# RMS-norm inverse root in the tail stage, moved to a per-token column form and spread back through PSUM

A Trainium2 kernel in raw Bass, reviewed for correctness before it was run.

## The reference

~~~python
import jax, jax.numpy as jnp
from jax import lax
import numpy as np
D_MODEL = 2048
BATCH = 1
SEQ = 512
DEPTH = 1
GRID_W = 64
CTX_LEN = 256
MLA_HEADS = 6
MLA_NOPE = 128
MLA_ROPE = 64
MLA_V = 128
MLA_Q_LORA = 512
MLA_KV_LORA = 256
ML_HEADS = 4
ML_DH = 192
ML_CHUNK = 64
ML_CONV = 3
NA_HEADS = 4
NA_DH = 128
NA_KR = 8
NA_KC = 16
D_FF = 256 * ((8 * D_MODEL // 3 + 255) // 256)
FFN_CONV = 3
ROPE_BASE = 10000.0
EPS = 1e-6
Q_BLOCK = 128
N_MOD = 6
MLA_W = MLA_HEADS * MLA_V
ML_W = ML_HEADS * ML_DH
NA_W = NA_HEADS * NA_DH
D_MIX = MLA_W + ML_W + NA_W
IN_SIZES = (MLA_Q_LORA, MLA_KV_LORA, MLA_ROPE, ML_W, ML_W, ML_W, ML_W, 2 * ML_HEADS, 2 * ML_HEADS, NA_W, NA_W, NA_W)
D_IN = sum(IN_SIZES)
IN_OFFSETS = tuple(sum(IN_SIZES[:i + 1]) for i in range(len(IN_SIZES) - 1))
kernel_name = 'hybrid_mla_mlstm_natten_convffn_dit'
def rmsnorm(x, g):
    xf = x.astype(jnp.float32)
    y = xf * lax.rsqrt(jnp.mean(xf * xf, axis=-1, keepdims=True) + EPS)
    return (y * g.astype(jnp.float32)).astype(x.dtype)
def dwconv(x, w, b):
    k = w.shape[0]
    pad = k // 2
    y = lax.conv_general_dilated(x, w[:, None, :].astype(x.dtype), (1,), [(pad, pad)],
                                 dimension_numbers=('NWC', 'WIO', 'NWC'), feature_group_count=x.shape[-1])
    return y + b
def axial_rope(n_tokens, dim):
    t = jnp.arange(n_tokens)
    row = (t // GRID_W).astype(jnp.float32)
    col = (t % GRID_W).astype(jnp.float32)
    n_freq = dim // 4
    inv = ROPE_BASE ** (-jnp.arange(n_freq, dtype=jnp.float32) / n_freq)
    ang = jnp.concatenate([row[:, None] * inv, col[:, None] * inv], axis=-1)
    return jnp.cos(ang), jnp.sin(ang)
def apply_rope(x, cos, sin):
    xp = x.astype(jnp.float32).reshape(x.shape[:-1] + (x.shape[-1] // 2, 2))
    x1, x2 = xp[..., 0], xp[..., 1]
    y = jnp.stack([x1 * cos - x2 * sin, x1 * sin + x2 * cos], axis=-1)
    return y.reshape(x.shape).astype(x.dtype)
def ada_mod(cond, w, b):
    return jnp.split(jax.nn.silu(cond) @ w + b, N_MOD, axis=-1)
def block_attention(q, k, v, scale):
    B, S, H, dq = q.shape
    dv = v.shape[-1]
    nb = S // Q_BLOCK
    qb = jnp.moveaxis(q.reshape(B, nb, Q_BLOCK, H, dq), 1, 0)
    def attend(qi):
        s = jnp.einsum('bqhd,bkhd->bhqk', qi, k).astype(jnp.float32) * scale
        p = jax.nn.softmax(s, axis=-1).astype(v.dtype)
        return jnp.einsum('bhqk,bkhd->bqhd', p, v)
    o = lax.map(attend, qb)
    return jnp.moveaxis(o, 0, 1).reshape(B, S, H * dv)
def mla_qkv(q_lat_in, kv_lat_in, k_rope_in, q_norm, kv_norm, w_uq, w_uk, w_uv, rope):
    B, S, _ = q_lat_in.shape
    q = (rmsnorm(q_lat_in, q_norm) @ w_uq).reshape(B, S, MLA_HEADS, MLA_NOPE + MLA_ROPE)
    c_kv = rmsnorm(kv_lat_in, kv_norm)
    k_nope = (c_kv @ w_uk).reshape(B, S, MLA_HEADS, MLA_NOPE)
    v = (c_kv @ w_uv).reshape(B, S, MLA_HEADS, MLA_V)
    q_nope, q_rope = q[..., :MLA_NOPE], q[..., MLA_NOPE:]
    k_rope = k_rope_in
    if rope is not None:
        cos, sin = rope
        q_rope = apply_rope(q_rope, cos[:, None, :], sin[:, None, :])
        k_rope = apply_rope(k_rope, cos, sin)
    k_rope = jnp.broadcast_to(k_rope[:, :, None, :], (B, S, MLA_HEADS, MLA_ROPE))
    return (jnp.concatenate([q_nope, q_rope], axis=-1), jnp.concatenate([k_nope, k_rope], axis=-1), v)
def mlstm_prepare(q_in, k_in, v_in, o_in, i_in, f_in, conv_w, conv_b, i_bias, f_bias):
    B, S, _ = q_in.shape
    qk = jax.nn.silu(dwconv(jnp.concatenate([q_in, k_in], axis=-1), conv_w, conv_b))
    def heads(a):
        return a.reshape(B, S, ML_HEADS, ML_DH).transpose(0, 2, 1, 3).astype(jnp.float32)
    def gates(a, bias):
        return (a.reshape(B, S, 2, ML_HEADS) + bias).astype(jnp.float32).transpose(2, 0, 3, 1)
    q = heads(qk[..., :ML_W])
    k = heads(qk[..., ML_W:]) * (ML_DH ** -0.5)
    v = heads(v_in)
    log_i = gates(i_in, i_bias)
    log_f = jax.nn.log_sigmoid(gates(f_in, f_bias))
    o = jax.nn.sigmoid(o_in)
    return q, k, v, log_i, log_f, o
def mlstm_scan(q, k, v, log_i, log_f, state):
    B, H, S, d = q.shape
    L = ML_CHUNK
    nc = S // L
    def chunks(a):
        return jnp.moveaxis(a.reshape((B, H, nc, L) + a.shape[3:]), 2, 0)
    lower = jnp.tril(jnp.ones((L, L), dtype=bool))
    def step(carry, inp):
        C, n, m = carry
        qc, kc, vc, li, lf = inp
        b = jnp.cumsum(lf, axis=-1)
        dmat = jnp.where(lower, b[..., :, None] - b[..., None, :] + li[..., None, :], -jnp.inf)
        g = b + m[..., None]
        m_t = jnp.maximum(g, dmat.max(axis=-1))
        w_loc = jnp.exp(dmat - m_t[..., None])
        w_st = jnp.exp(g - m_t)
        a = jnp.einsum('bhtd,bhsd->bhts', qc, kc) * w_loc
        num = w_st[..., None] * jnp.einsum('bhvd,bhtd->bhtv', C, qc) + jnp.einsum('bhts,bhsv->bhtv', a, vc)
        den = w_st * jnp.einsum('bhd,bhtd->bht', n, qc) + a.sum(axis=-1)
        h = num / jnp.maximum(jnp.abs(den), jnp.exp(-m_t))[..., None]
        b_end = b[..., -1]
        e_log = b_end[..., None] - b + li
        m_new = jnp.maximum(b_end + m, e_log.max(axis=-1))
        decay = jnp.exp(b_end + m - m_new)
        e = jnp.exp(e_log - m_new[..., None])
        C_new = decay[..., None, None] * C + jnp.einsum('bhs,bhsv,bhsd->bhvd', e, vc, kc)
        n_new = decay[..., None] * n + jnp.einsum('bhs,bhsd->bhd', e, kc)
        return (C_new, n_new, m_new), h
    state, h = lax.scan(step, state, (chunks(q), chunks(k), chunks(v), chunks(log_i), chunks(log_f)))
    return state, jnp.moveaxis(h, 0, 2).reshape(B, H, S, d)
def mlstm_bidirectional(ctx_in, lat_in):
    qc, kc, vc, lic, lfc, oc = ctx_in
    ql, kl, vl, lil, lfl, ol = lat_in
    B, H, _, d = ql.shape
    h_ctx = jnp.zeros_like(qc)
    h_lat = jnp.zeros_like(ql)
    for direction in range(2):
        if direction == 1:
            flip = lambda a: jnp.flip(a, axis=2)
        else:
            flip = lambda a: a
        init = (jnp.zeros((B, H, d, d), jnp.float32), jnp.zeros((B, H, d), jnp.float32), jnp.zeros((B, H), jnp.float32))
        st_ctx, hc = mlstm_scan(flip(qc), flip(kc), flip(vc), flip(lic[direction]), flip(lfc[direction]), init)
        _, hl = mlstm_scan(flip(ql), flip(kl), flip(vl), flip(lil[direction]), flip(lfl[direction]), st_ctx)
        h_ctx = h_ctx + flip(hc)
        h_lat = h_lat + flip(hl)
    def merge(h, o):
        return (h.transpose(0, 2, 1, 3).reshape(o.shape) * o).astype(o.dtype)
    return merge(h_ctx, oc), merge(h_lat, ol)
def neighbourhood_attention(q, k, v, k_ctx, v_ctx, rpb):
    B, S, H, d = q.shape
    rows = S // GRID_W
    kr = min(NA_KR, rows)
    kc = NA_KC
    scale = d ** -0.5
    qg = q.reshape(B, rows, GRID_W, H, d)
    kg = k.reshape(B, rows, GRID_W, H, d)
    vg = v.reshape(B, rows, GRID_W, H, d)
    cols = jnp.arange(GRID_W)
    col_idx = jnp.clip(cols - kc // 2, 0, GRID_W - kc)[:, None] + jnp.arange(kc)[None, :]
    dc = col_idx - cols[:, None] + (NA_KC - 1)
    n_loc = kr * kc
    def one_row(r):
        r0 = jnp.clip(r - kr // 2, 0, rows - kr)
        kn = lax.dynamic_slice_in_dim(kg, r0, kr, axis=1)[:, :, col_idx]
        vn = lax.dynamic_slice_in_dim(vg, r0, kr, axis=1)[:, :, col_idx]
        qr = lax.dynamic_index_in_dim(qg, r, axis=1, keepdims=False)
        dr = r0 + jnp.arange(kr) - r + (NA_KR - 1)
        bias = rpb[:, dr[None, :, None], dc[:, None, :]].astype(jnp.float32)
        s_loc = jnp.einsum('bqhd,brqchd->bhqrc', qr, kn).astype(jnp.float32) * scale + bias
        s_ctx = jnp.einsum('bqhd,bkhd->bhqk', qr, k_ctx).astype(jnp.float32) * scale
        s = jnp.concatenate([s_loc.reshape(B, H, GRID_W, n_loc), s_ctx], axis=-1)
        p = jax.nn.softmax(s, axis=-1).astype(v.dtype)
        p_loc = p[..., :n_loc].reshape(B, H, GRID_W, kr, kc)
        return (jnp.einsum('bhqrc,brqchd->bqhd', p_loc, vn)
                + jnp.einsum('bhqk,bkhd->bqhd', p[..., n_loc:], v_ctx))
    o = lax.map(one_row, jnp.arange(rows))
    return jnp.moveaxis(o, 0, 1).reshape(B, S, H * d)
def token_mixers(hn_ctx, hn_lat, w_in, mla_q_norm, mla_kv_norm, mla_w_uq, mla_w_uk, mla_w_uv,
                 ml_conv_w, ml_conv_b, ml_i_bias, ml_f_bias, na_rpb, w_out, rope, need_ctx_out):
    pc = jnp.split(hn_ctx @ w_in, IN_OFFSETS, axis=-1)
    pl = jnp.split(hn_lat @ w_in, IN_OFFSETS, axis=-1)
    mq_c, mk_c, mv_c = mla_qkv(pc[0], pc[1], pc[2], mla_q_norm, mla_kv_norm, mla_w_uq, mla_w_uk, mla_w_uv, None)
    mq_l, mk_l, mv_l = mla_qkv(pl[0], pl[1], pl[2], mla_q_norm, mla_kv_norm, mla_w_uq, mla_w_uk, mla_w_uv, rope)
    mla_scale = (MLA_NOPE + MLA_ROPE) ** -0.5
    mla_lat = block_attention(mq_l, jnp.concatenate([mk_c, mk_l], axis=1), jnp.concatenate([mv_c, mv_l], axis=1), mla_scale)
    ml_ctx, ml_lat = mlstm_bidirectional(
        mlstm_prepare(pc[3], pc[4], pc[5], pc[6], pc[7], pc[8], ml_conv_w, ml_conv_b, ml_i_bias, ml_f_bias),
        mlstm_prepare(pl[3], pl[4], pl[5], pl[6], pl[7], pl[8], ml_conv_w, ml_conv_b, ml_i_bias, ml_f_bias))
    def na_heads(a):
        return a.reshape(a.shape[0], a.shape[1], NA_HEADS, NA_DH)
    nq_c, nk_c, nv_c = na_heads(pc[9]), na_heads(pc[10]), na_heads(pc[11])
    na_lat = neighbourhood_attention(na_heads(pl[9]), na_heads(pl[10]), na_heads(pl[11]), nk_c, nv_c, na_rpb)
    out_lat = jnp.concatenate([mla_lat, ml_lat, na_lat], axis=-1) @ w_out
    if not need_ctx_out:
        return None, out_lat
    mla_ctx = block_attention(mq_c, mk_c, mv_c, mla_scale)
    na_ctx = block_attention(nq_c, nk_c, nv_c, NA_DH ** -0.5)
    out_ctx = jnp.concatenate([mla_ctx, ml_ctx, na_ctx], axis=-1) @ w_out
    return out_ctx, out_lat
def conv_ffn(hn, w_up, conv_w, conv_b, w_down):
    u = dwconv(hn @ w_up, conv_w, conv_b)
    gate, val = jnp.split(u, 2, axis=-1)
    return (jax.nn.silu(gate) * val) @ w_down
def setup_inputs(seed: int = 0) -> dict:
    key = jax.random.key(seed)
    ks = jax.random.split(key, 25)
    f32 = jnp.float32
    L = DEPTH
    def nrm(i, shape, scale):
        return jax.random.normal(ks[i], shape, f32) * scale
    return {
        'x': nrm(0, (BATCH, SEQ, D_MODEL), 1.0),
        'c': nrm(1, (BATCH, D_MODEL), 1.0),
        'ctx': nrm(2, (BATCH, CTX_LEN, D_MODEL), 1.0),
        'c_ctx': nrm(3, (D_MODEL,), 1.0),
        'ada_w': nrm(4, (L, D_MODEL, N_MOD * D_MODEL), 0.5 * D_MODEL ** -0.5),
        'ada_b': nrm(5, (L, N_MOD * D_MODEL), 0.02),
        'norm1_g': 1.0 + nrm(6, (L, D_MODEL), 0.02),
        'norm2_g': 1.0 + nrm(7, (L, D_MODEL), 0.02),
        'w_in': nrm(8, (L, D_MODEL, D_IN), D_MODEL ** -0.5),
        'mla_q_norm': 1.0 + nrm(9, (L, MLA_Q_LORA), 0.02),
        'mla_kv_norm': 1.0 + nrm(10, (L, MLA_KV_LORA), 0.02),
        'mla_w_uq': nrm(11, (L, MLA_Q_LORA, MLA_HEADS * (MLA_NOPE + MLA_ROPE)), MLA_Q_LORA ** -0.5),
        'mla_w_uk': nrm(12, (L, MLA_KV_LORA, MLA_HEADS * MLA_NOPE), MLA_KV_LORA ** -0.5),
        'mla_w_uv': nrm(13, (L, MLA_KV_LORA, MLA_HEADS * MLA_V), MLA_KV_LORA ** -0.5),
        'ml_conv_w': nrm(14, (L, ML_CONV, 2 * ML_W), ML_CONV ** -0.5),
        'ml_conv_b': nrm(15, (L, 2 * ML_W), 0.02),
        'ml_i_bias': nrm(16, (L, 2, ML_HEADS), 0.1),
        'ml_f_bias': jnp.linspace(3.0, 6.0, ML_HEADS, dtype=f32) + nrm(17, (L, 2, ML_HEADS), 0.1),
        'na_rpb': nrm(18, (L, NA_HEADS, 2 * NA_KR - 1, 2 * NA_KC - 1), 0.1),
        'w_out': nrm(19, (L, D_MIX, D_MODEL), D_MIX ** -0.5),
        'ffn_w_up': nrm(20, (L, D_MODEL, 2 * D_FF), D_MODEL ** -0.5),
        'ffn_conv_w': nrm(21, (L, FFN_CONV, 2 * D_FF), FFN_CONV ** -0.5),
        'ffn_conv_b': nrm(22, (L, 2 * D_FF), 0.02),
        'ffn_w_down': nrm(23, (L, D_FF, D_MODEL), D_FF ** -0.5),
        'final_norm_g': 1.0 + nrm(24, (D_MODEL,), 0.02),
    }
def reference(x, c, ctx, c_ctx, ada_w, ada_b, norm1_g, norm2_g, w_in, mla_q_norm, mla_kv_norm,
              mla_w_uq, mla_w_uk, mla_w_uv, ml_conv_w, ml_conv_b, ml_i_bias, ml_f_bias, na_rpb, w_out,
              ffn_w_up, ffn_conv_w, ffn_conv_b, ffn_w_down, final_norm_g):
    rope = axial_rope(x.shape[1], MLA_ROPE)
    h = x
    hc = ctx
    for l in range(DEPTH):
        last = l == DEPTH - 1
        sh1, sc1, g1, sh2, sc2, g2 = ada_mod(c[:, None, :], ada_w[l], ada_b[l])
        sh1c, sc1c, g1c, sh2c, sc2c, g2c = ada_mod(c_ctx[None, :], ada_w[l], ada_b[l])
        hn_lat = rmsnorm(h, norm1_g[l]) * (1.0 + sc1) + sh1
        hn_ctx = rmsnorm(hc, norm1_g[l]) * (1.0 + sc1c) + sh1c
        mix_ctx, mix_lat = token_mixers(hn_ctx, hn_lat, w_in[l], mla_q_norm[l], mla_kv_norm[l], mla_w_uq[l],
                                        mla_w_uk[l], mla_w_uv[l], ml_conv_w[l], ml_conv_b[l], ml_i_bias[l],
                                        ml_f_bias[l], na_rpb[l], w_out[l], rope, not last)
        h = h + g1 * mix_lat
        h = h + g2 * conv_ffn(rmsnorm(h, norm2_g[l]) * (1.0 + sc2) + sh2,
                              ffn_w_up[l], ffn_conv_w[l], ffn_conv_b[l], ffn_w_down[l])
        if not last:
            hc = hc + g1c * mix_ctx
            hc = hc + g2c * conv_ffn(rmsnorm(hc, norm2_g[l]) * (1.0 + sc2c) + sh2c,
                                     ffn_w_up[l], ffn_conv_w[l], ffn_conv_b[l], ffn_w_down[l])
    return rmsnorm(h, final_norm_g)
_drawn_inputs = setup_inputs
def setup_inputs(seed=0):
    import zlib
    import numpy as np
    out = dict(_drawn_inputs(seed))
    spreads = {}
    factors = {'ctx': 3.367,
     'ada_b': 2.983,
     'norm1_g': 8.0,
     'norm2_g': 8.0,
     'mla_q_norm': 8.0,
     'mla_kv_norm': 8.0,
     'mla_w_uq': 3.843,
     'mla_w_uk': 4.146,
     'ml_conv_w': 2.955,
     'ml_conv_b': 64.0,
     'ml_i_bias': 28.896,
     'na_rpb': 8.0,
     'ffn_conv_b': 8.0,
     'final_norm_g': 8.212}
    for name, (base, spread) in spreads.items():
        noise = np.random.default_rng([zlib.crc32(name.encode()), seed]).standard_normal(out[name].shape)
        drawn = base * np.exp(spread * noise) if base else spread * noise
        out[name] = __import__('jax').numpy.asarray(drawn.astype(out[name].dtype))
    for name, factor in factors.items():
        out[name] = (out[name] * factor).astype(out[name].dtype)
    return out
~~~

## The kernel before

This version passed the check below.

Parts that the change does not touch are left out, as marked.

~~~python
from contextlib import ExitStack
import concourse.bass as bass
from concourse import mybir
F32 = mybir.dt.float32
F32R = mybir.dt.float32r
ACT = mybir.ActivationFunctionType
ALU = mybir.AluOpType
AX_X = mybir.AxisListType.X
P = 128
DM, SEQ, CTX = 2048, 512, 256
TOK = SEQ + CTX
KT = DM // P
GRID_W = 64
ROWS = SEQ // GRID_W
MLA_H, NOPE, ROPE, MLA_V, Q_LORA, KV_LORA = 6, 128, 64, 128, 512, 256
ML_H, ML_D = 4, 192
ML_W = ML_H * ML_D
HALF = ML_D // 2
NA_H, NA_D, NA_KR, NA_KC = 4, 128, 8, 16
NA_W = NA_H * NA_D
DFF = 256 * ((8 * DM // 3 + 255) // 256)
FT = DFF // P
GROUPS = 4
GT = FT // GROUPS
MLA_SCALE = float(NOPE + ROPE) ** -0.5
NA_SCALE = float(NA_D) ** -0.5
ML_SCALE = float(ML_D) ** -0.5
EPS = 1e-6
NEG = -1e30
QT = SEQ // P
KEYT = TOK // P
RPB_W = 128
RPB_C0 = GRID_W - 1 - (NA_KC - 1)
SLAB_R = 2 * ROWS - 2
OFF = [0]
for _n in (Q_LORA, KV_LORA, ROPE, ML_W, ML_W, ML_W, ML_W, 2 * ML_H, 2 * ML_H, NA_W, NA_W, NA_W):
    OFF.append(OFF[-1] + _n)
O_QL, O_KV, O_KR, O_MQ, O_MK, O_MV, O_MO, O_I, O_F, O_NQ, O_NK, O_NV = OFF[:-1]
def _tiles(at, width):
    return [at + P * n for n in range(width // P)]
BOTH = _tiles(O_KV, KV_LORA) + [None] + _tiles(O_NK, NA_W) + _tiles(O_MK, ML_W) + _tiles(O_MV, ML_W) + _tiles(O_NV, NA_W)
LAT = _tiles(O_QL, Q_LORA) + _tiles(O_MQ, ML_W) + _tiles(O_MO, ML_W) + _tiles(O_NQ, NA_W)
IN_TILES = BOTH + LAT
NB, NI = len(BOTH), len(IN_TILES)
NFB = 4
FIRST = BOTH[:NFB] + LAT[:1]
LATER = BOTH[NFB:] + LAT[1:]
CONV = _tiles(O_MQ, ML_W) + _tiles(O_MK, ML_W)
VALS = _tiles(O_MV, ML_W) + _tiles(O_NV, NA_W)
V_COLS = P * len(VALS)
# ... lines 51 to 56 left out
KINDS = [kind_of(col) for col in LATER]
CONVS = [u for u, kind in enumerate(KINDS) if kind == "conv"]
VU = [u for u, kind in enumerate(KINDS) if kind == "value"]
def row_of(col):
    return P * IN_TILES.index(col)
R_KR = P * IN_TILES.index(None)
R_GATE = R_KR + ROPE
# ... lines 64 to 74 left out
GROUND = 210688
RING_F = 98304
T_W0 = 48768
T_X = 142976
def build_program(nc, A, out):
    outer = ExitStack()
    with outer:
        def sb(name, shape, dt=F32, ctx=outer):
            return ctx.enter_context(nc.sbuf_tensor(name, shape, dt))
        def ps(name, shape, ctx):
            return ctx.enter_context(nc.psum_tensor(name, shape, F32))
        def sem(name):
            return outer.enter_context(nc.semaphore(name))
        proj = nc.dram_tensor("proj", [NI * P, TOK], F32, kind="Internal").ap()
        mix = nc.dram_tensor("mix", [DM, SEQ], F32, kind="Internal").ap()
        vtok = nc.dram_tensor("vtok", [TOK, V_COLS], F32, kind="Internal").ap()
# ... lines 91 to 113 left out
        def front_sem(name):
            spent.append(front.enter_context(nc.semaphore(name)))
# ... lines 116 to 119 left out
def stage_front(nc, A, sb, ps, sem, pool_sem, proj, vtok, ones, eps, mod, bias_ada, g1col, g2col, gfcol, sc_ffn, lat):
    HB = KT // 2
    RING = 6
    NF = NFB + 1
    ORDER = (0, 2, 1, 3, 4)
    with ExitStack() as ctx:
# ... lines 126 to 200 left out
        REST = NI - NF
        PAIRS = REST // 2
        MID = (NB - NFB) // 2
# ... lines 204 to 211 left out
        with nc.Block() as block:
# ... lines 213 to 249 left out
            def _(pool):
                nc.gpsimd.memset(cs[:, :, :], 0.0).then_inc(const, 1)
                nc.gpsimd.memset(ones[:, :], 1.0).then_inc(const, 1)
                nc.gpsimd.memset(eps[:, :], EPS).then_inc(const, 1)
                pool.dma_start(g1col[:, :], A["norm1"]).then_inc(c_ld, 16)
                pool.dma_start(g2col[:, :], A["norm2"]).then_inc(c_ld, 16)
                pool.dma_start(gfcol[:, :], A["normf"]).then_inc(c_ld, 16)
                pool.dma_start(bias_ada[:, :], A["ada_b"]).then_inc(c_ld, 16)
                pool.dma_start(pick2[:, :], A["pick2"]).then_inc(c_ld, 16)
                pool.dma_start(ident2[:, :], A["ident"]).then_inc(c_ld, 16)
                pool.dma_start(lat["gq"][:, :], A["qn"]).then_inc(c_ld, 16)
                pool.dma_start(lat["gk"][:, :], A["kvn"]).then_inc(c_ld, 16)
# ... lines 262 to 289 left out
            def take(act, u):
# ... lines 291 to 293 left out
                if KINDS[u] == "conv":
# ... lines 295 to 297 left out
                    nc.scalar.activation(st[slot][:, 0:w], pt[s][:, 0:w], ACT.Identity, bias=cw[:, c, 3:4],
                                         scale=cw[:, c, 1:2]).then_inc(mid_ok, 1)
                else:
                    nc.scalar.activation(st[slot][:, 0:w], pt[s][:, 0:w], ACT.Sigmoid if KINDS[u] == "gate" else ACT.Copy
# ... lines 302 to 340 left out
            def _(act):
# ... lines 342 to 352 left out
                nc.scalar.activation(rstd[:, 0:SEQ], px[:, 0, :], ACT.Sqrt, bias=eps[:, 0:1],
                                     scale=1.0 / DM).then_inc(rt, 1)
                nc.scalar.activation(rstd[:, SEQ:TOK], px[:, 1, 0:CTX], ACT.Sqrt, bias=eps[:, 0:1],
                                     scale=1.0 / DM).then_inc(rt, 1)
                act.wait_ge(acc_ok, KT)
                for j in range(KT):
# ... lines 359 to 407 left out
            def _(dve):
                for k in range(KT):
                    dve.wait_ge(sq_ok, k + 1)
                    if k == 0:
                        nc.vector.tensor_copy(ssum, st[0][:, :]).then_inc(acc_ok, 1)
                    else:
                        dve.wait_ge(acc_ok, k)
                        nc.vector.tensor_tensor(ssum, ssum, st[k % 2][:, :], ALU.add).then_inc(acc_ok, 1)
                dve.wait_ge(rt, 1)
                nc.vector.reciprocal(rstd[:, 0:SEQ], rstd[:, 0:SEQ]).then_inc(rs, 1)
                dve.wait_ge(rt, 2)
                nc.vector.reciprocal(rstd[:, SEQ:TOK], rstd[:, SEQ:TOK]).then_inc(rs, 1)
                dve.wait_ge(rs, 2)
                def normed(k):
                    nc.vector.tensor_tensor(x32(k), x32(k), rstd, ALU.mult).then_inc(xn, 1)
                normed(0)
                dve.wait_ge(c_ld, 128)
# ... lines 425 to 510 left out
            def first_products(pe, k, part):
                pe.wait_ge(hl, k + 1)
                pe.wait_ge(wfl, k + 1)
                if k == 0:
                    pe.wait_ge(rt, 2)
                for e, t in tuple(enumerate(ORDER))[part]:
                    lat = pt[t][:, 0:SEQ] if t < 2 else px[:, t - 2, :]
# ... lines 518 to 549 left out
            def _(pe):
                pe.wait_ge(const, 3)
                pe.wait_ge(acc_ok, KT)
                nc.tensor.matmul(px[:, 0, :], ones[:, :], ssum[:, 0:SEQ], start=True, stop=True)
                nc.tensor.matmul(px[:, 1, 0:CTX], ones[:, :], ssum[:, SEQ:TOK], start=True, stop=True).then_inc(ss_mm, 1)
                pe.wait_ge(silu_ok, 1)
                for j in range(KT):
# ... lines 557 to 626 left out
SM_AT = 58368
ML_AT = 99840
RING_AT = ML_AT + 81920
WORK_AT = 47360
ARENA = 203776
NSM_AT = 80128
LOADED = (MLA_H * MLA_V + ML_W) // P
LOW_EARLY = 6
SLOTS_R = 5
ORDER_R = (4, 5, 0, 1, 2, 3)
def stage_mix(nc, A, sb, ps, sem, proj, vtok, mix, ones, eps, front, spent, lat, early):
    rrow = nc.dram_tensor("rrow", [2 * ML_H, KEYT, SEQ], F32, kind="Internal").ap()
    em = nc.dram_tensor("em", [2 * ML_H, SEQ], F32, kind="Internal").ap()
# ... lines 640 to 659 left out
def stage_mla(nc, A, arena, ps, sem, proj, ones, eps, ident, rqs, rows_st, front, spent, ml, lat):
# ... lines 661 to 663 left out
    QK, KK = Q_LORA // P, KV_LORA // P
    HD = NOPE + ROPE
    PAIR = MLA_H // 2
# ... lines 667 to 681 left out
    R = arena.at("l_r_rows", [36, KEYT, SEQ], 178816)
# ... lines 683 to 714 left out
    JOBS = [("qn", h) for h in range(MLA_H)] + [("qr", i) for i in range(PAIR)] + \
           [("kn", h) for h in range(MLA_H)] + [("v", n) for n in range(KEYT)]
    with ExitStack() as c2:
# ... lines 718 to 720 left out
        with nc.Block() as block:
            @block.sync
            def _(sp):
# ... lines 724 to 731 left out
                sp.dma_start(rope[:, :, :], A["rope"]).then_inc(r_ld, 16)
                sp.dma_start(ident[:, :], A["ident"]).then_inc(r_ld, 16)
                for s in spent:
                    sp.sem_clear(s)
# ... lines 736 to 757 left out
            def _(act):
# ... lines 759 to 761 left out
                for k in range(QK):
                    nc.scalar.activation(qg[:, k, :], ql[:, k, :], ACT.Copy, scale=gq[:, k:k + 1]).then_inc(qg_ok, 1)
                act.wait_ge(qg_ok, QK)
                nc.scalar.activation(ql[:, :, :], ql[:, :, :], ACT.Square).then_inc(sq_ok, 1)
                act.wait_ge(k_ld, 16)
                nc.scalar.activation(sqk[:, :, :], kl[:, :, :], ACT.Square).then_inc(sq_ok, 1)
                act.wait_ge(abs_ok, 1)
                nc.scalar.activation(E, E, ACT.Exp, scale=-1.0).then_inc(exp_ok, 1)
                act.wait_ge(onep_ok, 1)
                nc.scalar.activation(L, U1, ACT.Ln).then_inc(ln_ok, 1)
# ... lines 772 to 783 left out
                for j, (kind, n) in enumerate(JOBS):
                    if j == 2:
                        act.wait_ge(ss_ok, 1)
                        nc.scalar.activation(rqs[:, :], sum_ps[0][:, 0:QT], ACT.Sqrt, bias=eps[:, 0:1],
                                             scale=1.0 / Q_LORA).then_inc(rt, 1)
                        act.wait_ge(ss_ok, 2)
                        nc.scalar.activation(rk[:, :], sum_ps[1][:, 0:TOK], ACT.Sqrt, bias=eps[:, 0:1],
                                             scale=1.0 / KV_LORA).then_inc(rt, 1)
                    if kind != "qr":
                        read(j)
                act.wait_ge(m_ok, 1)
                nc.scalar.activation(emr[0:4, :], M[0:4, CTX:TOK], ACT.Exp, scale=-1.0).then_inc(em_ok, 1)
                nc.scalar.activation(emr[32:36, :], M[32:36, CTX:TOK][:, ::-1], ACT.Exp, scale=-1.0).then_inc(em_ok, 1)
            @block.vector
            def _(dve):
# ... lines 799 to 821 left out
                then(nc.vector.scalar_tensor_tensor(L, GF, 0.0, L, ALU.min, ALU.subtract))
                dve.wait_ge(rt, 1)
                nc.vector.reciprocal(rqs[:, :], rqs[:, :]).then_inc(rs, 1)
                dve.wait_ge(rs, 1)
                nc.vector.tensor_scalar(rqs[:, :], rqs[:, :], MLA_SCALE, None, ALU.mult).then_inc(rs, 1)
                dve.wait_ge(rt, 2)
                nc.vector.reciprocal(rk[:, :], rk[:, :]).then_inc(rs, 1)
                dve.wait_ge(rs, 3)
                for n in range(KK):
                    nc.vector.scalar_tensor_tensor(kl[:, n, :], kl[:, n, :], gk[:, n:n + 1], rk[:, :], ALU.mult,
# ... lines 832 to 881 left out
            def _(pe):
                for j, (kind, n) in enumerate(JOBS):
                    if j == 2:
                        pe.wait_ge(sq_ok, 1)
                        for t in range(QT):
                            for k in range(QK):
                                mm = nc.tensor.matmul(sum_ps[0][:, t:t + 1], ql[:, k, t * P:(t + 1) * P], ones[:, 0:1],
                                                      start=(k == 0), stop=(k == QK - 1), skip_group_check=True)
                        mm.then_inc(ss_ok, 1)
                        pe.wait_ge(sq_ok, 2)
                        for k in range(KK):
                            flags = dict(start=(k == 0), stop=(k == KK - 1))
                            nc.tensor.matmul(sum_ps[1][:, 0:SEQ], ones[:, :], sqk[:, k, 0:SEQ], **flags)
                            mm = nc.tensor.matmul(sum_ps[1][:, SEQ:TOK], ones[:, :], sqk[:, k, SEQ:TOK], **flags)
                        mm.then_inc(ss_ok, 1)
                    if j >= 2:
                        pe.wait_ge(ev[j % 2], j // 2)
# ... lines 899 to 932 left out
    return q_n, q_r, k_n, k_r, v
def stage_heads(nc, A, arena, ps, sem, proj, vtok, mix, ident, rqs, rows_st, mla, ml, na, early):
    with ExitStack() as ctx:
        banks = ps("m_banks", [P, 8, SEQ], ctx)
# ... lines 937 to 1095 left out
def softmax(nc, arena, at, sem, tag, heads, score, v, scale, bias, ident, lag, s_ps, t_ps, o_ps):
    D = P
    UNITS = heads * QT
# ... lines 1099 to 1124 left out
    def tensor(pe, drain=None, after=None, ready=None):
        def values(h):
            pe.wait_ge(ta_ok, QT * (h + 1))
            pe.wait_ge(tv_ok, QT * (h + 1))
            if h >= 1:
                pe.wait_ge(ol_ok if bias else oe_ok, h)
            for k in range(KEYT):
                mm = nc.tensor.matmul(o_ps, v[:, k, h * D:(h + 1) * D], pT[h % 2][:, k, :],
                                      start=(k == 0), stop=(k == KEYT - 1))
            mm.then_inc(o_ok, 1)
        for u in range(UNITS + lag):
            if u < UNITS:
                if u >= 2:
                    pe.wait_ge(b_ok if bias else e_ok, u - 1)
                if ready:
                    ready(u)
# ... lines 1141 to 1157 left out
    def vector(dve, after=None, head_low=None):
        def turned(w):
# ... lines 1160 to 1163 left out
            nc.vector.tensor_copy(pT[h % 2][:, 4:KEYT, t * P:(t + 1) * P],
                                  t_ps[:, 4 * P:KEYT * P].rearrange("p (k q) -> p k q", q=P)).then_inc(tv_ok, 1)
        def inverse(u):
            dve.wait_ge(e_ok, u + 1)
            nc.vector.reciprocal(rinv[:, u:u + 1], rsum[:, u:u + 1]).then_inc(r_ok, 1)
        def low(h):
            dve.wait_ge(oe_ok, h + 1)
            head_low(h)
        for u in range(UNITS + lag):
            if u < UNITS:
                dve.wait_ge(s_ok, u + 1)
                if bias:
                    if u >= 2:
                        dve.wait_ge(e_ok, u - 1)
                    nc.vector.scalar_tensor_tensor(sc[u % 2][:, 0:SEQ], s_ps[u % 2][:, 0:SEQ], scale,
                                                   bias(u // QT, u % QT), ALU.mult, ALU.add).then_inc(mx_ok, 1)
                    nc.vector.tensor_scalar(sc[u % 2][:, SEQ:TOK], s_ps[u % 2][:, SEQ:TOK], scale, None,
                                            ALU.mult).then_inc(b_ok, 1)
                    dve.wait_ge(mx_ok, u + 1)
                    dve.wait_ge(b_ok, u + 1)
                    nc.vector.tensor_reduce(nm[:, u:u + 1], sc[u % 2][:, :], AX_X, ALU.max,
                                            negate=True).then_inc(nm_ok, 1)
                else:
                    nc.vector.tensor_reduce(mx[:, u:u + 1], s_ps[u % 2][:, 0:TOK], AX_X, ALU.max).then_inc(mx_ok, 1)
# ... lines 1188 to 1203 left out
    def gpsimd(pool, after=None):
        for u in range(UNITS):
            pool.wait_ge(r_ok, u + 1)
            if u >= lag:
                pool.wait_ge(t_ok, u - lag + 1)
            nc.gpsimd.tensor_scalar(pn[u % lag][:, :], pr[u % lag][:, :], rinv[:, u:u + 1], None, ALU.mult).then_inc(n_ok, 1)
            if after:
                after(u)
    def scalar(act, head_out, drain=None, after=None):
# ... lines 1213 to 1222 left out
        for u in range(UNITS + lag):
            if u < UNITS:
# ... lines 1225 to 1227 left out
                src, k = (sc[u % 2][:, :], 1.0) if bias else (s_ps[u % 2][:, 0:TOK], scale(u % QT))
                nc.scalar.activation(pr[u % lag][:, :], src, ACT.Exp, bias=nm[:, u:u + 1], scale=k,
                                     accum_out=rsum[:, u:u + 1]).then_inc(e_ok, 1)
            elif drain:
# ... lines 1232 to 1241 left out
def mlstm(nc, arena, sem, ml, bank):
    ORDER = ORDER_R
    UNITS = ML_H * KEYT
    SLOTS = SLOTS_R
    AHEAD = 3
# ... lines 1247 to 1252 left out
    DEN = slice(HALF, P)
# ... lines 1254 to 1319 left out
    def weights(act, n):
# ... lines 1321 to 1328 left out
        for d in (1, 0):
            w = SEQ if st >= QT else lat_widths(st)[1 - d]
            nc.scalar.activation(ring[s][:, at:at + w], ring[s][:, at:at + w], ACT.Exp,
                                 bias=ccol[:, st, 32 * d + h:32 * d + h + 1]).then_inc(w_ok, 1)
            at += w
    def scalar(act):
# ... lines 1335 to 1360 left out
    def invert(dve, h, d):
        dve.wait_ge(d_ok, 4 * h + 3 + d)
        nc.vector.reciprocal(dinv[DEN, d, :], dinv[DEN, d, :]).then_inc(i_ok, 1)
    def scaled(dve, h, d):
        dve.wait_ge(bc_ok, 2 * h + d + 1)
# ... lines 1366 to 1411 left out
    def spread(pe, h, d):
        pe.wait_ge(i_ok, 2 * h + d + 1)
        if 2 * h + d >= 1:
            pe.wait_ge(h_ok, 4 * h + 2 * d)
        nc.tensor.matmul(b_ps, pick[:, :], dinv[:, d, :], start=True, stop=True).then_inc(bc_ok, 1)
    def tensor(pe):
        def values(n):
# ... lines 1419 to 1421 left out
            for d in range(2):
                for a in range(2):
# ... lines 1424 to 1430 left out
                    mm = nc.tensor.matmul(o_ps[d][a][:, to], v[:, st, 2 * h + a, :], ring[s][:, frm], start=(i == 0),
                                          stop=(i == KEYT - 1), skip_group_check=True)
            mm.then_inc(v_ok, 1)
        pe.wait_ge(z_ok, 2)
# ... lines 1435 to 1446 left out
def stage_tail(nc, A, out, ground, ps, sem, ones, eps, mod, sc_ffn, gfcol, early):
    UP = 2 * GT
    PER = UP + KT
    SLOTS = GT + 1
    with ExitStack() as ctx:
        u_hi = ground.at("f_u_hi", [P, SLOTS, SEQ], 0, F32R)
        raw = [early["raw"], ground.at("f_raw1", [P, KT, P], 24576)]
        w_hi = [early["w_hi"], ground.at("f_hi1", [P, KT, P], 32768, F32R)]
        y = [ground.at("f_gate", [P, SEQ], 40960), ground.at("f_val", [P, SEQ], 43008)]
        ssum = ground.at("f_square_sum", [P, SEQ], 45056)
        conv = ground.at("f_conv", [P, 2 * FT, 4], 47104)
        warm = ground.at("f_root_warm", [P, 1], 48512)
        h = ground.at("h", [P, KT, SEQ], 73344)
        u_lo = ground.at("f_u_lo", [P, SLOTS, SEQ], 106112, F32R)
        w_lo = [early["w_lo"], ground.at("f_lo1", [P, KT, P], 130688, F32R)]
        full = [ground.at(f"f_full{n}", [P, SEQ], 138880 + 2048 * n) for n in range(2)]
        x_hi, x_lo, x_raw = early["x_hi"], early["x_lo"], early["x_raw"]
        rstd = ssum[:, :]
        sq = [y[0][:, :], y[1][:, :]]
        pt = [ps(f"f_ps{s}", [P, SEQ], ctx) for s in range(2)]
        pn = ps("f_pn", [P, SEQ], ctx)
        x_ld = sem("o_x_loaded")
        mh_ok, ml_ok = early["mh_ok"], early["ml_ok"]
        conv_ld = sem("f_conv_loaded")
        sq_ok = sem("f_square_done")
        acc = sem("f_sum_step")
        ss_ok = sem("f_sum_ready")
        rt = sem("f_root_done")
        rs = sem("f_rstd_done")
        xn = sem("f_x_normed")
        hh = sem("f_hn_hi_done")
        hl = sem("f_hn_lo_done")
        w_ld = [early["w_ld"], sem("f_w_loaded1")]
        hi_ok, lo_ok = early["hi_ok"], early["lo_ok"]
        mm_ok = sem("f_mm_done")
        mid_ok = sem("f_conv_middle")
        left_ok = sem("f_conv_left")
        ev_ok = sem("f_psum_read")
        gate_ok = sem("f_gate_silu")
        u_ok = sem("f_u_full")
# ... lines 1487 to 1496 left out
            return F0 + UP + PER * (g - 1) + KT + 2 * j
        def down_tile(g, m):
            return F0 + UP + PER * g + 2 * m + (2 if g < GROUPS - 1 else 0)
        def slot(g, j):
            return GT if isinstance(j, int) and j == 0 and g % 2 == 1 else j
        with nc.Block() as block:
            def load(sp, t, s, src, kt):
                if positive(t - 1):
                    sp.wait_ge(lo_ok, t - 1)
                sp.dma_start(raw[s][:, 0:kt, :], src.rearrange("o p k m -> (o p) k m")).then_inc(w_ld[s], 16)
            @block.sync
            def _(sp):
                load(sp, 1, 1, A["w_out"][1:2, :, :, :], KT)
                sp.dma_start(h[:, :, :], A["xT"].rearrange("(k p) t -> p k t", p=P)).then_inc(x_ld, 16)
                sp.dma_start(conv[:, :, :], A["ffn_conv"]).then_inc(conv_ld, 16)
                with sp.Fori(1, KT // 2) as i:
                    for s in range(2):
                        load(sp, 2 * i + s, s, A["w_out"][bass.ds(2 * i + s, 1), :, :, :], KT)
                def ups(g, a, b):
                    with sp.Fori(a, b) as j:
                        for s in range(2):
                            load(sp, up_tile(g, j) + s, s, A["w_up"][bass.ds(UP * g + 2 * j + s, 1), :, :, :], KT)
                def first(g):
                    for s in range(2):
                        load(sp, up_tile(g, 0) + s, s, A["w_up"][UP * g + s:UP * g + s + 1, :, :, :], KT)
                first(0)
                ups(0, 1, GT)
                for g in range(GROUPS):
                    if g + 1 < GROUPS:
                        first(g + 1)
                    with sp.Fori(0, KT // 2) as m:
# ... lines 1528 to 1539 left out
                nc.gpsimd.tensor_tensor(w_lo[1][:, :, :], raw[1][:, :, :], w_hi[1][:, :, :].bitcast(F32),
                                        ALU.subtract).then_inc(lo_ok, 1)
            def split_hi(act, t, s, i, kt):
                act.wait_ge(w_ld[s], 16 * (i + 1))
                if positive(t - 1):
                    act.wait_ge(mm_ok, t - 1)
                nc.scalar.activation(w_hi[s][:, 0:kt, :], raw[s][:, 0:kt, :], ACT.Copy).then_inc(hi_ok, 1)
            def square(act, t, n, m, s):
                act.wait_ge(ev_ok, t + 1)
                if positive(n - 1):
                    act.wait_ge(acc, n)
                nc.scalar.activation(sq[s], h[:, bass.ds(m, 1), :].rearrange("p a t -> p (a t)"),
                                     ACT.Square).then_inc(sq_ok, 1)
            def root(act, n):
                act.wait_ge(ss_ok, n)
                nc.scalar.activation(rstd, pn[:, :], ACT.Sqrt, bias=eps[:, 0:1], scale=1.0 / DM).then_inc(rt, 1)
            def middle(act, g, j, s):
                t, n = up_tile(g, j) + s, GT * g + j
                act.wait_ge(mm_ok, t + 1)
                if positive(n):
                    act.wait_ge(u_ok, n)
                col = bass.ds(2 * n + s, 1)
                nc.scalar.activation(y[s][:, :], pt[s][:, :], ACT.Identity,
                                     bias=conv[:, col, 3:4].rearrange("p a b -> p (a b)"),
                                     scale=conv[:, col, 1:2].rearrange("p a b -> p (a b)")).then_inc(mid_ok, 1)
            @block.scalar
            def _(act):
                def out_pair(i, last):
                    split_hi(act, 2 * i + 1, 1, i, KT)
                    square(act, 2 * i, 2 * i, 2 * i, 0)
                    split_hi(act, 2 * i + 2, 0, i + 1, KT)
                    if last:
                        nc.scalar.activation(warm[:, :], eps[:, :], ACT.Sqrt)
                    square(act, 2 * i + 1, 2 * i + 1, 2 * i + 1, 1)
                out_pair(0, False)
                with act.Fori(1, KT // 2 - 1) as i:
                    out_pair(i, False)
                out_pair(KT // 2 - 1, True)
                split_hi(act, F0 + 1, 1, KT // 2, KT)
                root(act, 1)
                act.wait_ge(mm_ok, F0)
                for k in range(KT):
                    act.wait_ge(xn, k + 1)
                    nc.scalar.activation(x_hi[:, k, :], full[k % 2][:, :], ACT.Identity,
                                         bias=mod[:, 3 * KT + k, 0:1]).then_inc(hh, 1)
                act.wait_ge(conv_ld, 16)
                def pair(g, j, i, after):
# ... lines 1587 to 1606 left out
                for g in range(GROUPS):
# ... lines 1608 to 1612 left out
                    def down(m, last):
# ... lines 1614 to 1618 left out
                        if final:
                            if last:
                                nc.scalar.activation(warm[:, :], eps[:, :], ACT.Sqrt)
                            square(act, t + 2 * m + 1, KT + 2 + 2 * m, 2 * m + 1, 1)
                    with act.Fori(0, KT // 2 - 1) as m:
                        down(m, False)
                    down(KT // 2 - 1, True)
                    if not final:
                        ups(g + 1)
                root(act, 2)
            def split_lo(dve, t, s, kt):
                dve.wait_ge(hi_ok, t + 1)
# ... lines 1631 to 1633 left out
                                        ALU.subtract).then_inc(lo_ok, 1)
            def outer(dve, g, j, s):
                n, t = GT * g + j, up_tile(g, j) + s
                col = bass.ds(2 * n + s, 1)
                dve.wait_ge(mid_ok, 2 * n + s + 1)
                nc.vector.scalar_tensor_tensor(y[s][:, 1:SEQ], pt[s][:, 0:SEQ - 1], conv[:, col, 0:1].rearrange(
                    "p a b -> p (a b)"), y[s][:, 1:SEQ], ALU.mult, ALU.add).then_inc(left_ok, 1)
                dve.wait_ge(left_ok, 2 * n + s + 1)
                nc.vector.scalar_tensor_tensor(y[s][:, 0:SEQ - 1], pt[s][:, 1:SEQ], conv[:, col, 2:3].rearrange(
                    "p a b -> p (a b)"), y[s][:, 0:SEQ - 1], ALU.mult, ALU.add).then_inc(ev_ok, 1)
            def add(dve, t, m, s, group):
                dve.wait_ge(mm_ok, t + 1)
                ht = h[:, bass.ds(m, 1), :].rearrange("p a t -> p (a t)")
                nc.vector.scalar_tensor_tensor(ht, pt[s][:, :], mod[:, bass.ds(group * KT + m, 1), 0:1].rearrange(
                    "p a b -> p (a b)"), ht, ALU.mult, ALU.add).then_inc(ev_ok, 1)
            def add_square(dve, n, q, s):
                dve.wait_ge(sq_ok, q + 1)
                dve.wait_ge(acc, n + 1)
                nc.vector.tensor_tensor(ssum[:, :], ssum[:, :], sq[s], ALU.add).then_inc(acc, 1)
            @block.vector
            def _(dve):
                for k in range(LOW_EARLY, LOADED):
                    dve.wait_ge(mh_ok, k + 1)
                    nc.vector.tensor_tensor(x_lo[:, k, :], x_raw[:, k, :], x_hi[:, k, :].bitcast(F32),
                                            ALU.subtract).then_inc(ml_ok, 1)
                nc.vector.memset(ssum[:, :], 0.0).then_inc(acc, 1)
                dve.wait_ge(x_ld, 16)
                def out_pair(i):
                    split_lo(dve, 2 * i + 1, 1, KT)
                    add(dve, 2 * i, 2 * i, 0, 2)
                    add_square(dve, 2 * i, 2 * i, 0)
                    split_lo(dve, 2 * i + 2, 0, KT)
                    add(dve, 2 * i + 1, 2 * i + 1, 1, 2)
                    add_square(dve, 2 * i + 1, 2 * i + 1, 1)
                out_pair(0)
                with dve.Fori(1, KT // 2) as i:
                    out_pair(i)
                dve.wait_ge(rt, 1)
                nc.vector.reciprocal(rstd, rstd).then_inc(rs, 1)
                dve.wait_ge(rs, 1)
                def normed(k):
                    if k >= 2:
                        dve.wait_ge(hl, k - 1)
                    nc.vector.scalar_tensor_tensor(full[k % 2][:, :], h[:, k, :], sc_ffn[:, k:k + 1], rstd,
                                                   ALU.mult, ALU.mult).then_inc(xn, 1)
                normed(0)
                for k in range(KT):
                    if k + 1 < KT:
                        normed(k + 1)
                    dve.wait_ge(hh, k + 1)
                    nc.vector.scalar_tensor_tensor(x_lo[:, k, :], full[k % 2][:, :], mod[:, 3 * KT + k, 0:1],
                                                   x_hi[:, k, :].bitcast(F32), ALU.add, ALU.subtract).then_inc(hl, 1)
                dve.wait_ge(hl, KT)
                def pair(g, j, after):
                    t, n = up_tile(g, j), GT * g + j
# ... lines 1689 to 1709 left out
                for g in range(GROUPS):
# ... lines 1711 to 1716 left out
                        add(dve, t + 2 * m, 2 * m, 0, 5)
                        if final:
                            add_square(dve, KT + 1 + 2 * m, KT + 2 * m, 0)
                        if not (last and final):
                            split_lo(dve, t + 2 * m + 2, 0, KT if last else GT)
                        add(dve, t + 2 * m + 1, 2 * m + 1, 1, 5)
                        if final:
                            add_square(dve, KT + 2 + 2 * m, KT + 2 * m + 1, 1)
                    if final:
                        nc.vector.memset(ssum[:, :], 0.0).then_inc(acc, 1)
                    with dve.Fori(0, KT // 2 - 1) as m:
                        down(m, False)
                    down(KT // 2 - 1, True)
                    if not final:
                        ups(g + 1)
                dve.wait_ge(rt, 2)
                nc.vector.reciprocal(rstd, rstd).then_inc(rs, 1)
                dve.wait_ge(rs, 2)
                for k in range(KT):
                    nc.vector.scalar_tensor_tensor(h[:, k, :], h[:, k, :], gfcol[:, k:k + 1], rstd,
                                                   ALU.mult, ALU.mult).then_inc(fin, 1)
            def product(pe, t, s, slots, v_hi, v_lo, first=False):
                pe.wait_ge(lo_ok, t + 1)
                if positive(t - 1):
                    pe.wait_ge(ev_ok, t - 1)
                for k, c in enumerate(slots):
                    if first and k < LOADED:
                        pe.wait_ge(ml_ok, k + 1)
                    for n, (w, v) in enumerate(((w_hi, v_hi), (w_hi, v_lo), (w_lo, v_hi))):
                        mm = nc.tensor.matmul(pt[s][:, :], w[s][:, k, :], v[:, c, :], start=(k == 0 and n == 0),
                                              stop=(k == len(slots) - 1 and n == 2))
                mm.then_inc(mm_ok, 1)
            def first_pair(pe):
                pe.wait_ge(ev_ok, F0)
                for k in range(KT):
                    pe.wait_ge(hl, k + 1)
                    for s in range(2):
                        if k == 0:
                            pe.wait_ge(lo_ok, F0 + 1 + s)
                        for n, (w, v) in enumerate(((w_hi, x_hi), (w_hi, x_lo), (w_lo, x_hi))):
                            mm = nc.tensor.matmul(pt[s][:, :], w[s][:, k, :], v[:, k, :], start=(k == 0 and n == 0),
                                                  stop=(k == KT - 1 and n == 2))
                        if k == KT - 1:
                            mm.then_inc(mm_ok, 1)
            @block.tensor
            def _(pe):
                every = range(KT)
                product(pe, 0, 0, every, x_hi, x_lo, True)
                product(pe, 1, 1, every, x_hi, x_lo)
                with pe.Fori(1, KT // 2) as i:
                    product(pe, 2 * i, 0, every, x_hi, x_lo)
                    product(pe, 2 * i + 1, 1, every, x_hi, x_lo)
                pe.wait_ge(acc, KT + 1)
                nc.tensor.matmul(pn[:, :], ones[:, :], ssum[:, :], start=True, stop=True).then_inc(ss_ok, 1)
                first_pair(pe)
                def ups(g):
                    with pe.Fori(1, GT) as j:
                        for s in range(2):
                            product(pe, up_tile(g, j) + s, s, every, x_hi, x_lo)
                ups(0)
                for g in range(GROUPS):
                    if g + 1 < GROUPS:
                        for s in range(2):
                            product(pe, up_tile(g + 1, 0) + s, s, every, x_hi, x_lo)
                    pe.wait_ge(ul_ok, GT * (g + 1))
                    with pe.Fori(0, KT // 2) as m:
                        for s in range(2):
                            product(pe, down_tile(g, m) + s, s, [slot(g, j) for j in range(GT)], u_hi, u_lo)
                    if g + 1 < GROUPS:
                        ups(g + 1)
                pe.wait_ge(acc, 2 * KT + 2)
                nc.tensor.matmul(pn[:, :], ones[:, :], ssum[:, :], start=True, stop=True).then_inc(ss_ok, 1)
def layouts(x, c, ctx, c_ctx, ada_w, ada_b, norm1_g, norm2_g, w_in, mla_q_norm, mla_kv_norm,
            mla_w_uq, mla_w_uk, mla_w_uv, ml_conv_w, ml_conv_b, ml_i_bias, ml_f_bias, na_rpb, w_out,
            ffn_w_up, ffn_conv_w, ffn_conv_b, ffn_w_down, final_norm_g):
    import numpy as np
    def cols(v):
        return v.reshape(-1, P).T
    def tiled(w):
        return w.reshape(w.shape[0] // P, P, w.shape[1] // P, P).transpose(2, 1, 0, 3)
    def at(col):
        if col is None:
            part = np.concatenate([w_in[0][:, O_KR:O_KR + ROPE], w_in[0][:, O_I:O_I + 4 * ML_H]], axis=1)
            return np.concatenate([part, np.zeros((DM, P - part.shape[1]), part.dtype)], axis=1)
        return w_in[0][:, col:col + P]
    a = {
        "xT": x[0].T, "ctxT": ctx[0].T, "cc": np.stack([cols(c[0]), cols(c_ctx)], axis=2),
        "ada_first": ada_w[0][:, 0:2 * DM].reshape(2, KT // 2, P, 2, KT, P).transpose(4, 0, 2, 1, 3, 5).reshape(2 * KT, P, KT * P),
        "ada_rest": ada_w[0][:, 2 * DM:].reshape(KT, P, 4, DM).transpose(0, 2, 1, 3), "ada_b": cols(ada_b[0]),
        "norm1": cols(norm1_g[0]), "norm2": cols(norm2_g[0]), "normf": cols(final_norm_g),
        "w_first": np.concatenate([at(t) for t in FIRST], axis=1).reshape(KT, P, (NFB + 1) * P),
        "w_in": tiled(np.concatenate([at(t) for t in LATER], axis=1)),
        "w_out": tiled(w_out[0]),
    }
    up = ffn_w_up[0].reshape(DM, 2, FT, P).transpose(0, 2, 1, 3).reshape(DM, 2 * DFF)
    a["w_up"] = tiled(up)
    down = ffn_w_down[0].reshape(GROUPS, GT, P, KT, P).transpose(0, 3, 2, 1, 4)
# ... lines 1814 to 1826 left out
def constants():
# ... lines 1828 to 1845 left out
    pick[HALF] = 1.0
    return {"ident": np.eye(P, dtype=np.float32), "rope": np.concatenate([rope] * 2), "window": np.concatenate([window] * 2)[:, ::-1],
            "causal": causal.astype(np.float32), "pick": pick, "pick2": pick2}
def kernel(**inputs):
# ... lines 1850 to 1854 left out
    A = {n: nc.dram_tensor(f"in_{n}", v.shape, mybir.dt.from_np(v.dtype), kind="ExternalInput").ap()
         for n, v in arrays.items()}
    out = nc.dram_tensor("out_T", (DM, SEQ), F32, kind="ExternalOutput").ap()
# ... lines 1858 to 1861 left out
~~~

## The change

The tail stage needs 1/sqrt(mean square) per token twice: before the FFN and for the final norm. Instead of spreading the sum to all partitions and running the root and reciprocal over [128, 512], the sums are taken as four columns of 128 tokens, so the root and reciprocal touch only [128, 4]. The reciprocal is then multiplied into an identity to give four diagonal blocks. A ones-matmul spreads these blocks over all partitions into a PSUM bank, which the normalising instructions read directly.

~~~diff
--- before.py
+++ after.py
@@ -1460,15 +1460,22 @@
         u_lo = ground.at("f_u_lo", [P, SLOTS, SEQ], 106112, F32R)
         w_lo = [early["w_lo"], ground.at("f_lo1", [P, KT, P], 130688, F32R)]
         full = [ground.at(f"f_full{n}", [P, SEQ], 138880 + 2048 * n) for n in range(2)]
         x_hi, x_lo, x_raw = early["x_hi"], early["x_lo"], early["x_raw"]
-        rstd = ssum[:, :]
+        unit = ground.at("f_unit", [P, P], T_X + 65536)
+        diag = ground.at("f_diag", [P, SEQ // P, P], 138880)
+        rcol = ground.at("f_root", [P, SEQ // P], T_X + 66048)
         sq = [y[0][:, :], y[1][:, :]]
         pt = [ps(f"f_ps{s}", [P, SEQ], ctx) for s in range(2)]
         pn = ps("f_pn", [P, SEQ], ctx)
+        pc = ps("f_pc", [P, SEQ], ctx)
+        rstd = pn[:, :]
         x_ld = sem("o_x_loaded")
         mh_ok, ml_ok = early["mh_ok"], early["ml_ok"]
         conv_ld = sem("f_conv_loaded")
+        unit_ld = sem("f_unit_loaded")
+        dg = sem("f_diag_done")
+        rb = sem("f_root_spread")
         sq_ok = sem("f_square_done")
         acc = sem("f_sum_step")
         ss_ok = sem("f_sum_ready")
         rt = sem("f_root_done")
@@ -1508,8 +1515,9 @@
             def _(sp):
                 load(sp, 1, 1, A["w_out"][1:2, :, :, :], KT)
                 sp.dma_start(h[:, :, :], A["xT"].rearrange("(k p) t -> p k t", p=P)).then_inc(x_ld, 16)
                 sp.dma_start(conv[:, :, :], A["ffn_conv"]).then_inc(conv_ld, 16)
+                sp.dma_start(unit[:, :], A["ident"]).then_inc(unit_ld, 16)
                 with sp.Fori(1, KT // 2) as i:
                     for s in range(2):
                         load(sp, 2 * i + s, s, A["w_out"][bass.ds(2 * i + s, 1), :, :, :], KT)
                 def ups(g, a, b):
@@ -1551,9 +1559,9 @@
                 nc.scalar.activation(sq[s], h[:, bass.ds(m, 1), :].rearrange("p a t -> p (a t)"),
                                      ACT.Square).then_inc(sq_ok, 1)
             def root(act, n):
                 act.wait_ge(ss_ok, n)
-                nc.scalar.activation(rstd, pn[:, :], ACT.Sqrt, bias=eps[:, 0:1], scale=1.0 / DM).then_inc(rt, 1)
+                nc.scalar.activation(rcol[:, :], pc[:, 0:SEQ // P], ACT.Sqrt, bias=eps[:, 0:1], scale=1.0 / DM).then_inc(rt, 1)
             def middle(act, g, j, s):
                 t, n = up_tile(g, j) + s, GT * g + j
                 act.wait_ge(mm_ok, t + 1)
                 if positive(n):
@@ -1645,8 +1653,15 @@
                 dve.wait_ge(mm_ok, t + 1)
                 ht = h[:, bass.ds(m, 1), :].rearrange("p a t -> p (a t)")
                 nc.vector.scalar_tensor_tensor(ht, pt[s][:, :], mod[:, bass.ds(group * KT + m, 1), 0:1].rearrange(
                     "p a b -> p (a b)"), ht, ALU.mult, ALU.add).then_inc(ev_ok, 1)
+            def inverse(dve, n):
+                dve.wait_ge(rt, n)
+                nc.vector.reciprocal(rcol[:, :], rcol[:, :]).then_inc(rs, 1)
+                dve.wait_ge(rs, n)
+                for t in range(SEQ // P):
+                    nc.vector.tensor_scalar(diag[:, t, :], unit[:, :], rcol[:, t:t + 1], None, ALU.mult).then_inc(dg, 1)
+                dve.wait_ge(rb, n)
             def add_square(dve, n, q, s):
                 dve.wait_ge(sq_ok, q + 1)
                 dve.wait_ge(acc, n + 1)
                 nc.vector.tensor_tensor(ssum[:, :], ssum[:, :], sq[s], ALU.add).then_inc(acc, 1)
@@ -1667,11 +1682,10 @@
                     add_square(dve, 2 * i + 1, 2 * i + 1, 1)
                 out_pair(0)
                 with dve.Fori(1, KT // 2) as i:
                     out_pair(i)
-                dve.wait_ge(rt, 1)
-                nc.vector.reciprocal(rstd, rstd).then_inc(rs, 1)
-                dve.wait_ge(rs, 1)
+                dve.wait_ge(unit_ld, 16)
+                inverse(dve, 1)
                 def normed(k):
                     if k >= 2:
                         dve.wait_ge(hl, k - 1)
                     nc.vector.scalar_tensor_tensor(full[k % 2][:, :], h[:, k, :], sc_ffn[:, k:k + 1], rstd,
@@ -1728,11 +1742,9 @@
                         down(m, False)
                     down(KT // 2 - 1, True)
                     if not final:
                         ups(g + 1)
-                dve.wait_ge(rt, 2)
-                nc.vector.reciprocal(rstd, rstd).then_inc(rs, 1)
-                dve.wait_ge(rs, 2)
+                inverse(dve, 2)
                 for k in range(KT):
                     nc.vector.scalar_tensor_tensor(h[:, k, :], h[:, k, :], gfcol[:, k:k + 1], rstd,
                                                    ALU.mult, ALU.mult).then_inc(fin, 1)
             def product(pe, t, s, slots, v_hi, v_lo, first=False):
@@ -1757,8 +1769,18 @@
                             mm = nc.tensor.matmul(pt[s][:, :], w[s][:, k, :], v[:, k, :], start=(k == 0 and n == 0),
                                                   stop=(k == KT - 1 and n == 2))
                         if k == KT - 1:
                             mm.then_inc(mm_ok, 1)
+            def root(pe, n):
+                for t in range(SEQ // P):
+                    mm = nc.tensor.matmul(pc[:, t:t + 1], ssum[:, t * P:(t + 1) * P], ones[:, 0:1], start=True, stop=True,
+                                          skip_group_check=True)
+                mm.then_inc(ss_ok, 1)
+                for t in range(SEQ // P):
+                    pe.wait_ge(dg, (n - 1) * SEQ // P + t + 1)
+                    mm = nc.tensor.matmul(pn[:, t * P:(t + 1) * P], ones[:, :], diag[:, t, :], start=True, stop=True,
+                                          skip_group_check=True)
+                mm.then_inc(rb, 1)
             @block.tensor
             def _(pe):
                 every = range(KT)
                 product(pe, 0, 0, every, x_hi, x_lo, True)
@@ -1766,9 +1788,9 @@
                 with pe.Fori(1, KT // 2) as i:
                     product(pe, 2 * i, 0, every, x_hi, x_lo)
                     product(pe, 2 * i + 1, 1, every, x_hi, x_lo)
                 pe.wait_ge(acc, KT + 1)
-                nc.tensor.matmul(pn[:, :], ones[:, :], ssum[:, :], start=True, stop=True).then_inc(ss_ok, 1)
+                root(pe, 1)
                 first_pair(pe)
                 def ups(g):
                     with pe.Fori(1, GT) as j:
                         for s in range(2):
@@ -1784,9 +1806,9 @@
                             product(pe, down_tile(g, m) + s, s, [slot(g, j) for j in range(GT)], u_hi, u_lo)
                     if g + 1 < GROUPS:
                         ups(g + 1)
                 pe.wait_ge(acc, 2 * KT + 2)
-                nc.tensor.matmul(pn[:, :], ones[:, :], ssum[:, :], start=True, stop=True).then_inc(ss_ok, 1)
+                root(pe, 2)
 def layouts(x, c, ctx, c_ctx, ada_w, ada_b, norm1_g, norm2_g, w_in, mla_q_norm, mla_kv_norm,
             mla_w_uq, mla_w_uk, mla_w_uv, ml_conv_w, ml_conv_b, ml_i_bias, ml_f_bias, na_rpb, w_out,
             ffn_w_up, ffn_conv_w, ffn_conv_b, ffn_w_down, final_norm_g):
     import numpy as np
~~~

## The check

The check is the build for the chip, then a run in the instruction-level simulator with its race detector on. The run must end, and the outputs must be finite and agree with the reference within bounds. The ways it can end:

A. it passes
B. a data race: two accesses to the same memory (SBUF, PSUM or DRAM) that nothing orders, a PSUM bank conflict among them
C. a semaphore race: a wait that different increments can meet, or an increment or clear that is not ordered with a wait and can change what the wait sees
D. deadlock or hang: instructions wait on each other for ever, whether the build finds the cycle, the simulator stops, or the run times out
E. NaN or inf turns up in an output or on the way
F. wrong values: finite, but they differ from the reference by more than the check allows
G. a read of memory that was never written or still holds another tile's data, or an access out of bounds
H. the build refuses the kernel: no space, an operand or instruction that the hardware rules do not allow, or a check of the builder such as low-precision accumulation
I. the chip stops the program with an error

## The review, before the run

**Arithmetic and layout.** `matmul(pc[:, t:t + 1], ssum[:, t * P:(t + 1) * P], ones[:, 0:1])` gives pc[m, t] as the sum over partitions for token t·128+m. `diag[:, t, :]` is unit times `rcol[:, t:t + 1]`. `ones.T @ diag[:, t, :]` therefore puts rcol[n, t] in column t·128+n of every partition, which is the old `rstd` layout. All operands are F32, and products with 1 and sums with 0 keep the value. Scale 1/DM and eps are unchanged.

**SBUF placement.**
- DFF is 5632, so GT = 11 and SLOTS = 12. `u_lo` ends at 130688, `f_lo1` at 138880, and `full` covers 138880 to 142976.
- `diag` takes 2048 bytes at 138880, exactly `full[0]`.
- `x_hi` and `x_lo` appear to fill T_X to 208512. `unit` is 208512 to 209024 and `rcol` ends at 209040, below GROUND = 210688. No visible tail tensor lies there.

**`diag` against `full[0]`.** `normed(0)` writes `full[0]` only after `dve.wait_ge(rb, n)`. That increment sits on the last spreading matmul, and matmuls complete in order. In round two the old readers of `full` in the lines shown are closed by `dve.wait_ge(hh, k + 1)` and `dve.wait_ge(hl, KT)`.

**`rcol`.** ACT writes it and increments rt. DVE waits on rt, inverts in place, and waits on rs before using it as a pointer scalar. ACT's second write waits for ss_ok 2, which PE reaches only after the first four dg waits.

**`unit`.** It is loaded once. `dve.wait_ge(unit_ld, 16)` precedes the first use, and the second use follows on the same engine.

**PSUM.**
- There are four banks: two `pt`, `pn` and `pc`. The eight-bank tensor of the previous stage belongs to its own context.
- Each start flag clears the bank's bits but not its data, and every group is a single matmul, so earlier columns survive. The MLA stage already fills `sum_ps[0][:, t:t + 1]` column by column with `skip_group_check=True`.
- PE writes `pn` while DVE touches only SBUF. DVE reads `pn` after rb. While `first_pair` writes `pt`, DVE reads another bank.
- Round two rewrites `pn` only after dg 5 to 8, which DVE issues after all its `normed` reads.
- Each normalising instruction has one tensor input from PSUM, which is within the Trainium skill's "PSUM — Partial Sum Buffer" rule of at most one for VectorE.

**Counts.**
- `(n - 1) * SEQ // P + t + 1` gives 1 to 4, then 5 to 8; DVE supplies four dg increments per round.
- rb, rs, rt and ss_ok each step once per round.
- acc is 1+16 = 17 = KT+1, then 34 = 2·KT+2.

**Circular waits.** PE now blocks in the middle of `root` on dg. That needs DVE, then ACT, then ss_ok, which PE has already issued. From PE, ACT's preceding `split_hi(act, F0 + 1, ...)` needs only output products that PE finished earlier. DVE's work before `inverse(dve, 1)` needs no later PE instruction. The second round has the same shape.

**`ssum`.** It no longer holds the root. Its memset before the last group follows rt 1 on DVE, hence follows PE's read of it.

**Least trusted place.** `def root(pe, n)` has the same name, in the same Python scope, as `def root(act, n)`. If each `@block.…` decorator runs its body at once, ACT has already traced its own helper before the second definition exists. If bodies were deferred to the block's exit, ACT's `root(act, 1)` would resolve to the PE version, rt would never rise, and the program would hang or be refused. Nothing shown says bodies are deferred. Tracing at decoration is the simpler reading, since `Fori` and the instruction calls emit in place.

Smaller doubts are the omitted semaphore total, with three more added, and omitted allocations above 208512. The front stage's semaphores are cleared after use, apparently for reuse, which suggests room.

Chances: A 0.78, B 0.04, C 0.02, D 0.06, E 0.01, F 0.02, G 0.02, H 0.04, I 0.01.

Forecast: A

## The result

The version passed the check. It also gave the right result on a Trainium2 chip.

## Which parts matter

Each of these was run through the same check:

- the change without its part at lines 1732 to 1761 (from `dve.wait_ge(rt, 2)`) of the kernel before: deadlocked ("DeadlockException: Deadlock detected! / simulate(): machine quiescent with 18 timeline(s) still parked — deadlock: /   core 0 I-6769: parked on SemWait { wait: SyncWait { sync_type: semaphore, id: 165, ant_name: Some("f_sum_ready"), wait_mode: sem_ge_imm, wait_value: Some(1), wait_reg: None }, receive_overhead_ns: 8 }")
- the change without its part at lines 1770 to 1788 (from `nc.tensor.matmul(pn[:, :], ones[:, :], ssum[:, :], start=True, stop=Tr`) of the kernel before: read memory that it had not written, or went out of bounds ("RuntimeError: Attempt to read data for psum tensor f_pc (id: 13) accessed memory that's potentially conflicting with /   - m_banks (line 85, ")

## Why

The pass rests on one handshake, PE to ACT to DVE and back to PE, run twice. Its risky places are closed as follows.

**Order inside the tensor block's root.** The column products come first, and the last carries `mm.then_inc(ss_ok, 1)`. Only then does PE wait on `dg`. ACT waits `ss_ok` and raises `rt`. DVE waits `rt`, raises `rs` and four `dg`, then waits `rb`. PE's last spreading product raises `rb`. PE raises `ss_ok` before it waits on `dg`, and DVE raises the four `dg` before it waits on `rb`, so this handshake closes no circle. Had the `ss_ok` increment been put on the spreading products, PE would wait on `dg` before raising it, with DVE held by `rt` and ACT by `ss_ok` (not run).

**The run without lines 1732 to 1761.** That part holds both `inverse(dve, 2)` and the definition of `root(pe, n)`. The calls `root(pe, 1)` and `root(pe, 2)` stayed, and the only `root` left in that scope, in the lines shown, is ACT's. By the code, PE's call `root(pe, 1)` then begins with a wait for `ss_ok`, as ACT does at `root(act, 1)`. The old products that raised `ss_ok` had been replaced by the calls, and the new increment sat in the missing definition, so no increment was left. The tool reports a wait on `f_sum_ready` for value 1. It does not say which engine instruction I-6769 belongs to.

**One name, two helpers.** In the full version the scalar block must have used ACT's `root` before PE's definition replaced the name. Otherwise nothing would raise `rt`, and the pass would be impossible.

**The run without lines 1770 to 1788.** The two plain products into `pn` came back. They raise `ss_ok`, but nothing writes `pc`, so ACT's read of `pc[:, 0:SEQ // P]` met memory of `m_banks`. This shows that `f_pc` lies over the earlier stage's banks. In the full version the products for t = 0 to 3 write exactly the four columns that ACT reads. The four blocks of 128 likewise fill all 512 columns of `pn` before DVE reads them.

**Counts.** `(n - 1) * SEQ // P + t + 1` gives 1 to 4 and then 5 to 8, and `inverse` raises `dg` four times per round. `acc` reaches 1 + 16 = 17 and then 34, matching `KT + 1` and `2 * KT + 2`.

**Shared bytes.** `diag` occupies 138880 to 140928, all of `full[0]`. `dve.wait_ge(rb, n)` holds `normed(0)` until PE has read `diag`. Before round two, `dve.wait_ge(hl, KT)` has closed the uses of `full` in the lines shown. Without the wait on `rb`, `normed` could overwrite `diag` under PE and read `pn` too early (not run).

**Reuse of `rcol`.** `dve.wait_ge(rs, n)` stands between the reciprocal and its use as a per-partition scalar. The Trainium skill's "VectorE: DVE Perf Modes" reports that a `[P,1]` result of `tensor_reduce`, used as such an operand by the next instruction, was read stale on trn2 when no semaphore stood between the two.

**Numbers.** A product of ones with a diagonal block repeats each reciprocal on every partition, so `pn` holds, up to rounding, what `rstd` held before.

The runs do not settle whether `skip_group_check=True` was needed, or whether the change is faster. The neighbours of `unit` and `rcol` are partly in lines left out. The pass and the correct chip result are what speak for those addresses.

## On a chip

A simulator pass alone would leave open real engine timing; on a reader that runs ahead of a write on its own engine, the skill's Vector engine page says that the drain between instructions does not make this safe and that a semaphore removes the stale read, and the code has `dve.wait_ge(rs, n)`. The result states that this version was also right on a Trainium2 chip. Nothing shown gives the number of runs or any time.

## The review in hindsight

The forecast was right. The deciding step was the paragraph on circular waits: PE blocks on `dg`, but `ss_ok` "PE has already issued", so ACT and DVE can go on. The `rb` argument for `diag` over `full[0]` and the exact `dg` counts closed the other main dangers.

The place named as least trusted, the name `root` used twice, was well chosen. The pass shows that ACT's body was traced before PE's definition, which agrees with the reading that a block's body is traced at its decorator. The first run with a part left out shows what the shared name can do: with PE's definition gone, the call still found a function, ACT's, and the result was a deadlock at run time.

The review said that the previous stage's eight-bank tensor "belongs to its own context". That covers allocation but not stale contents. It did not state that the four columns of `pc` are all written before ACT reads them, although its layout paragraph implies it. The second run shows that this coverage matters. This is a small gap, not an error.

## What to carry to other kernels

When one engine's straight run of work becomes a round trip through others, list each engine's waits and increments in code order and check that each increment another engine needs in order to satisfy a wait stands before that wait. When a new PSUM tensor takes banks an earlier stage used, check that every column read has been written first. Where helpers for several engines share a name in one scope, check which definition each call finds: a wrong one can build and then wait for ever.
